# A change to a kernel

A Trainium2 kernel in Tile. Each change is traced through the code before it is run; then its result is given, and at the end why.

## The inputs

From the reference program:

~~~python
D_MODEL = 1024
BATCH = 1
SEQ = 1024
DEPTH = 2
DEC_BATCH = 8
DEC_SEQ = 1
PAST_LEN = 4096
PAGE_SIZE = 128
D_MIX = 2 * D_MODEL
ATT_HEADS = 8
ATT_KV_HEADS = 2
ATT_GROUP = ATT_HEADS // ATT_KV_HEADS
ATT_HEAD_DIM = 64
ATT_WIDTH = ATT_HEADS * ATT_HEAD_DIM
ATT_KV_WIDTH = ATT_KV_HEADS * ATT_HEAD_DIM
ATT_SCALE = ATT_HEAD_DIM ** -0.5
WINDOW = 128
ROPE_THETA = 500000.0
ROPE_DIM = ATT_HEAD_DIM // 4
LRU_WIDTH = 3 * D_MIX // 8
LRU_BLOCKS = 8
LRU_BLOCK = LRU_WIDTH // LRU_BLOCKS
LRU_C = 8.0
CONV_W = 4
SSD_WIDTH = D_MIX - ATT_WIDTH - LRU_WIDTH
SSD_HEAD_DIM = 64
SSD_HEADS = SSD_WIDTH // SSD_HEAD_DIM
SSD_GROUPS = 2
SSD_HPG = SSD_HEADS // SSD_GROUPS
SSD_STATE = 128
SSD_CHUNK = 128
SSD_CONV_CH = SSD_WIDTH + 2 * SSD_GROUPS * SSD_STATE
SPLIT_SIZES = (ATT_WIDTH, ATT_KV_WIDTH, ATT_KV_WIDTH, ATT_WIDTH,
               LRU_WIDTH, LRU_WIDTH,
               SSD_WIDTH, SSD_CONV_CH, SSD_HEADS)
D_IN_PROJ = int(sum(SPLIT_SIZES))
NORM_EPS = 1e-5
~~~

The reference program's inputs, by name, type and shape:

~~~text
x_prompt: float32 [1, 1024, 1024]
x_sample: float32 [8, 1, 1024]
cache_swa_k: float32 [2, 8, 128, 2, 64]
cache_swa_v: float32 [2, 8, 128, 2, 64]
state_lru_conv: float32 [2, 8, 3, 768]
state_lru_h: float32 [2, 8, 768]
state_ssd_conv: float32 [2, 8, 3, 1280]
state_ssd_h: float32 [2, 8, 12, 64, 128]
w_in: float32 [2, 1024, 4876]
w_out: float32 [2, 2048, 1024]
att_sinks: float32 [2, 8]
lru_conv_w: float32 [2, 4, 768]
lru_conv_b: float32 [2, 768]
lru_wa: float32 [2, 8, 96, 96]
lru_ba: float32 [2, 768]
lru_wx: float32 [2, 8, 96, 96]
lru_bx: float32 [2, 768]
lru_lambda: float32 [2, 768]
ssd_conv_w: float32 [2, 4, 1280]
ssd_conv_b: float32 [2, 1280]
ssd_dt_bias: float32 [2, 12]
ssd_a_log: float32 [2, 12]
ssd_d: float32 [2, 12]
ssd_norm_g: float32 [2, 768]
ln_g: float32 [2, 1024]
ln_b: float32 [2, 1024]
~~~

## The kernel

This version passes the check below. Parts that the changes do not touch are left out, as marked.

~~~python
import math
from contextlib import ExitStack
import numpy as np
import concourse.bass as bass
import concourse.tile as tile
from concourse import mybir
from concourse.masks import make_identity
from concourse._compat import with_exitstack
F32 = mybir.dt.float32
F32R = mybir.dt.float32r
AF = mybir.ActivationFunctionType
ALU = mybir.AluOpType
AX = mybir.AxisListType
P = 128
LAYERS = 2
T = 1024
DM = 1024
NS = 8
HALF = 512
WMAX = HALF + NS
WIN = 128
HEADS = 8
SHEADS = 12
ALPHA = (2.0 * LAYERS) ** 0.25
EPS = 1e-5
PAST = 4096
BIG = 1e30
B_K, B_V, B_Q, B_GA, B_XL, B_GL, B_Z, B_XBC = 0, 1, 2, 6, 10, 16, 22, 28
LS = 41
SS = 29
NH = 5
NS2 = 4
NE = 5
NU = 9
NQ = 3
ND = 4
NA = 3
NC = 3
YA = 1
YR = 3
DR = 1
@with_exitstack
def tile_trunk(ctx, tc, outs, x_t, cache_k, cache_v, st_lru_conv, st_ssd_conv, st_ssd_h, w_in, w_dt, w_out,
               gates_w, ssd_cols, lru_cols, ln_cols, ssd_d, att_sinks, sinks_s, ssd_dt_bias, ssd_a_log, ln_g, ln_b,
               rope_cos, rope_sin):
    (y_prompt, y_sample, p_swa_k, p_swa_v, p_lru_conv, p_lru_h, p_ssd_conv, p_ssd_h,
     s_swa_k, s_swa_v, s_lru_conv, s_lru_h, s_ssd_conv, s_ssd_h) = outs
    nc = tc.nc
    V, S, G, PE = nc.vector, nc.scalar, nc.gpsimd, nc.tensor
    dma = nc.sync.dma_start
    cp = ctx.enter_context(tc.tile_pool(name="cp", bufs=1))
    wp = ctx.enter_context(tc.tile_pool(name="wp", bufs=2))
    up = ctx.enter_context(tc.tile_pool(name="up", bufs=NU))
    wk = ctx.enter_context(tc.tile_pool(name="wk", bufs=1))
    dp = ctx.enter_context(tc.tile_pool(name="dp", bufs=2, space=bass.MemoryType.DRAM))
    ipp = ctx.enter_context(tc.tile_pool(name="ipp", bufs=2, space=bass.MemoryType.PSUM))
    mmp = ctx.enter_context(tc.tile_pool(name="mmp", bufs=4, space=bass.MemoryType.PSUM))
    def ip_tile():
        return ipp.tile([P, 2, 512], F32, tag="ip", name="ip")
    def mm_tile():
        return mmp.tile([P, 512], F32, tag="mm", name="mm")
    def u_tile(dt=F32):
        return up.tile([P, 4, WMAX], dt, tag="u", name="u")
    def ctile(shape, name, dt=F32):
        return cp.tile(shape, dt, tag=name, name=name)
    def wtile(shape, tag, bufs=1, dt=F32):
        return wk.tile(shape, dt, tag=tag, name=tag, bufs=bufs)
    def bview(src, off, dims):
        return bass.AP(tensor=src.tensor, offset=src.offset + off, ap=dims)
    ident = ctile([P, P], "ident")
    make_identity(nc, ident)
    tri = ctile([P, P], "tri")
    ones = ctile([P, P], "ones")
    amask = ctile([P, 256], "amask")
    bsel = ctile([64, NS], "bsel")
    eps_t = ctile([P, 2], "eps_t")
    swp = ctile([P, WMAX], "swp")
    turn = [0]
    gw = ctile([96, 2, 4, 96], "gw")
    key_h = [ctile([P, P + HALF], f"kh{v}", F32R) for v in range(2)]
    key_l = [ctile([P, P + HALF], f"kl{v}", F32R) for v in range(2)]
    vtok = ctile([P, 5, P], "vtok")
    sink_bc = ctile([P, LAYERS, HEADS], "sink_bc")
    sink_s = ctile([64, LAYERS], "sink_s")
    dtb_bc = ctile([P, LAYERS, SHEADS], "dtb_bc")
    a_bc = ctile([P, LAYERS, SHEADS], "a_bc")
    dcol = ctile([P, LAYERS, 6], "dcol")
    lru_p = ctile([P, 6, LAYERS * LS], "lru_p")
    ssd_p = ctile([P, 10, LAYERS * SS], "ssd_p")
    ln_p = ctile([P, 8, 2 * LAYERS], "ln_p")
    n4sp = ctile([P, 6 * LAYERS], "n4sp")
    p2sp = ctile([P, 6 * LAYERS], "p2sp")
    halo_l = ctile([P, 6, 3], "halo_l")
    halo_s = ctile([P, 10, 3], "halo_s")
    hl_last = ctile([P, 6], "hl_last")
    last_l = ctile([P, 11, 6], "last_l")
    last_s = ctile([P, 11, 10], "last_s")
    last_h = ctile([P, 9, 6], "last_h")
    wdt = ctile([P, LAYERS, 8, 24], "wdt", F32R)
    sel = ctile([24, SHEADS], "sel")
    hst = [ctile([P, 384], f"hst{g}") for g in range(2)]
    def prepare_attention():
        G.memset(amask, 0.0)
        G.affine_select(out=amask[:, 0:128], in_=amask[:, 0:128], compare_op=ALU.is_ge, fill=BIG, base=0,
                        pattern=[[1, P]], channel_multiplier=-1)
        G.affine_select(out=amask[:, 128:256], in_=amask[:, 128:256], compare_op=ALU.is_ge, fill=BIG, base=0,
                        pattern=[[-1, P]], channel_multiplier=1)
        for t in key_h:
            S.activation(t[:, :P], ident, AF.Copy, scale=0.0)
        for t in key_l:
            for c in range(5):
                S.activation(t[:, c * P:(c + 1) * P], ident, AF.Copy, scale=0.0)
        G.memset(swp, 0.0)
        dma(sink_bc, bview(att_sinks, 0, [[0, P], [HEADS, LAYERS], [1, HEADS]]))
        V.tensor_scalar(sink_bc, sink_bc, -1.0, None, op0=ALU.mult)
    def prepare_steps():
        raw = wtile([P, LAYERS, 8, SHEADS], "sd", ND)
        dma(raw, w_dt)
        for l in range(LAYERS):
            S.activation(wdt[:, l, :, 0:12], raw[:, l], AF.Copy)
            V.tensor_tensor(wdt[:, l, :, 12:24], raw[:, l], wdt[:, l, :, 0:12].bitcast(F32), ALU.subtract)
        V.tensor_tensor(sel, ident[:24, 0:12], ident[:24, 12:24], ALU.add)
    def prepare_sample():
        G.memset(bsel, 1.0)
        G.affine_select(out=bsel, in_=bsel, compare_op=ALU.is_ge, fill=0.0, base=0,
                        pattern=[[-HEADS, NS]], channel_multiplier=1)
        G.affine_select(out=bsel, in_=bsel, compare_op=ALU.is_ge, fill=0.0, base=HEADS - 1,
                        pattern=[[HEADS, NS]], channel_multiplier=-1)
        dma(sink_s, sinks_s)
    def softplus(out, v, t, n):
        e, w, q, s = t
        S.activation(e, v, AF.Abs)
        S.activation(e, e, AF.Exp, scale=-1.0)
        V.tensor_scalar(w, e, 2.0, None, op0=ALU.add)
        V.reciprocal(w, w)
        V.tensor_tensor(w, w, e, ALU.mult)
        V.tensor_tensor(q, w, w, ALU.mult)
        V.tensor_scalar(s, q, 1.0 / 17.0, None, op0=ALU.mult)
        for c in (15, 13, 11, 9, 7, 5, 3):
            V.scalar_tensor_tensor(s, s, 1.0 / c, q, op0=ALU.add, op1=ALU.mult)
        V.scalar_tensor_tensor(s, s, 1.0, w, op0=ALU.add, op1=ALU.mult)
        V.tensor_scalar(e, v, 0.0, None, op0=ALU.max)
        V.scalar_tensor_tensor(out, s, 2.0, e, op0=ALU.mult, op1=ALU.add)
    def prepare_ssd():
        dma(ssd_p, ssd_cols)
        dma(dcol, ssd_d)
        for l in range(LAYERS):
            o = l * SS + 24
            V.tensor_scalar(ssd_p[:, :, o:o + 5], ssd_p[:, :, o:o + 5], 0.5, None, op0=ALU.mult)
        G.memset(tri, 1.0)
        G.affine_select(out=tri, in_=tri, compare_op=ALU.is_ge, fill=0.0, base=0,
                        pattern=[[1, P]], channel_multiplier=-1)
        G.memset(ones, 1.0)
        G.memset(eps_t[:, 0:1], EPS)
        G.memset(eps_t[:, 1:2], 4.0 * EPS)
        dma(dtb_bc, bview(ssd_dt_bias, 0, [[0, P], [SHEADS, LAYERS], [1, SHEADS]]))
        dma(a_bc, bview(ssd_a_log, 0, [[0, P], [SHEADS, LAYERS], [1, SHEADS]]))
        S.activation(a_bc, a_bc, AF.Exp)
        V.tensor_scalar(a_bc, a_bc, -1.0, None, op0=ALU.mult)
    def prepare_lru():
        dma(lru_p, lru_cols)
        spt = ctile([P, 5, 6 * LAYERS], "spt")
        lam = ctile([P, 6 * LAYERS], "lam")
        for l in range(LAYERS):
            o = l * LS + 37
            V.tensor_scalar(lru_p[:, :, o:o + 2], lru_p[:, :, o:o + 2], 0.5, None, op0=ALU.mult)
            V.tensor_scalar(lam[:, 6 * l:6 * l + 6], lru_p[:, :, l * LS + 39], -1.0, None, op0=ALU.mult)
        softplus(spt[:, 4, :], lam, [spt[:, i, :] for i in range(4)], 12)
        V.tensor_scalar(n4sp, spt[:, 4, :], -4.0, None, op0=ALU.mult)
        V.tensor_scalar(p2sp, spt[:, 4, :], 2.0, None, op0=ALU.mult)
    tasks = []
    def spawn(stream, gen, delay=2):
        tasks.append([delay, stream, gen])
    def pump():
        for t in list(tasks):
            t[0] -= 1
            if t[0] <= 0:
                try:
                    t[0] = next(t[2])
                except StopIteration:
                    tasks.remove(t)
    def drain(*streams):
        while any(t[1] in streams for t in tasks):
            pump()
    def split(dh, dl, src):
        S.activation(dh, src, AF.Copy)
        G.tensor_tensor(dl, src, dh.bitcast(F32), ALU.subtract)
    def load_split(dh, dl, src, raw=None):
        raw = dl.bitcast(F32) if raw is None else raw
        dma(raw, src)
        S.activation(dh, raw, AF.Copy)
        V.tensor_tensor(dl, raw, dh.bitcast(F32), ALU.subtract)
    class W8:
        def __init__(self, src, nk, m):
            self.h = wp.tile([P, 1024], F32R, tag="wh", name="wh")
            self.l = wp.tile([P, 1024], F32R, tag="wl", name="wl")
            for i in range(2):
                cs = slice(512 * i, 512 * i + 512)
                raw = wp.tile([P, 512], F32, tag="wraw", name="wraw", bufs=3)
                dma(raw, src[:, cs])
                split(self.h[:, cs], self.l[:, cs], raw)
            self.h, self.l = (a.rearrange("p (k m) -> p k m", k=nk) for a in (self.h, self.l))
    queue, loaded = [], []
    def load_weights():
        while queue and len(loaded) < 2:
            k, a = queue.pop(0)
            loaded.append((k, W8(*a)))
    def weights(key):
        load_weights()
        k, w = loaded.pop(0)
        assert k == key
        return w
    def queue_in(l, block):
        queue.append(((l, block), (w_in[l, block], 8, P)))
    def queue_out(l, g, op):
        queue.append(((l, g, op), (w_out[l, g, op], 4, 256)))
    def mac3(out, wh, wl, xh, xl, first, last):
        PE.matmul(out, wh, xh, start=first, stop=False)
        PE.matmul(out, wh, xl, start=False, stop=False)
        PE.matmul(out, wl, xh, start=False, stop=last)
    def conv_tile(g, i):
        return 3 * g + i if i < 3 else 6 + 2 * (i - 3) + g
    def ssd_block(g, i):
        return B_XBC + conv_tile(g, i) if i < 5 else B_Z + 3 * g + i - 5
    def project(l, x, W, block):
        w = weights((l, block))
        ps = ip_tile()
        for c, (k0, k1) in (((0, (0, 4)), (0, (4, 8))) if W == HALF else ((0, (0, 8)), (1, (0, 8)))):
            pump()
            out, cs = pc(ps, W, c)
            for k in range(k0, k1):
                mac3(out, w.h[:, k, :], w.l[:, k, :], x[0][k // 4][:, k % 4, cs], x[1][k // 4][:, k % 4, cs],
                     k == 0, k == 7)
        return ps
    def chunks(W):
        return [slice(0, W)] if W == HALF else [slice(0, W // 2), slice(W // 2, W)]
    def pc(ps, W, c):
        if W == HALF:
            return ps[:, 0, :], slice(0, W)
        n = W // 2
        return ps[:, c, :n], slice(c * n, (c + 1) * n)
    def pv(ps, W, m=P):
        if W == HALF:
            return ps[:m, 0, :].rearrange("p (c n) -> p c n", c=2)
        return ps[:m, :, :W // 2]
    def sv(ap, W):
        return ap.rearrange("p (c n) -> p c n", c=2)
    def gate_silu(ps, W, out):
        th = wtile([P, WMAX], "ev", NE)
        S.activation(sv(th[:, :W], W), pv(ps, W), AF.Tanh, scale=0.5)
        V.scalar_tensor_tensor(sv(out, W), sv(th[:, :W], W), 1.0, pv(ps, W), op0=ALU.add, op1=ALU.mult)
    def conv(ps, half, W, prm, wo, so, halo, out, last):
        raw = wtile([P, WMAX + 3], "ev", NE)
        S.activation(sv(raw[:, 3:3 + W], W), pv(ps, W), AF.Copy)
        if half == 0:
            G.memset(raw[:, 0:3], 0.0)
            G.tensor_copy(halo, raw[:, HALF:HALF + 3])
        else:
            G.tensor_copy(raw[:, 0:3], halo)
        V.tensor_scalar(out, raw[:, 3:3 + W], prm[:, wo + 3:wo + 4], prm[:, wo + 4:wo + 5],
                        op0=ALU.mult, op1=ALU.add)
        for t in range(3):
            V.scalar_tensor_tensor(out[:, :HALF], raw[:, t:t + HALF], prm[:, wo + t:wo + t + 1],
                                   out[:, :HALF], op0=ALU.mult, op1=ALU.add)
            if half:
                V.scalar_tensor_tensor(out[:, HALF:], prm[:, so + t:so + t + 22:3],
                                       prm[:, wo + t:wo + t + 1], out[:, HALF:], op0=ALU.mult, op1=ALU.add)
        if half:
            G.tensor_copy(last, raw[:, HALF:HALF + 11])
    def rows_out(src, m, dsts):
        pt = mm_tile()
        PE.transpose(pt[:m, :P], src, ident)
        so = wtile([P, P], "q", NC)
        V.tensor_copy(so[:m], pt[:m, :P])
        for a, b, d in dsts:
            dma(d, so[a:b])
        return
        yield
    xd = {(0, half): x_t[:, half * HALF:(half + 1) * HALF + NS * half] for half in range(2)}
    def x_rows(l, half):
        xd[l, half] = dp.tile([DM, WMAX], F32, tag=f"xd{half}", name="xd")
        return xd[l, half]
    def new_x():
        return [[u_tile(F32R) for _ in range(2)] for _ in range(2)]
    def load_x(l, half, x):
        W = HALF + NS * half
        for k in range(8):
            raw = None if l else wtile([P, WMAX], "hb", NH)[:, :W]
            load_split(x[0][k // 4][:, k % 4, :W], x[1][k // 4][:, k % 4, :W], xd[l, half][k * P:(k + 1) * P, :W],
                       raw)
    def lru_project(st, l, half, x, j, what):
        W = HALF + NS * half
        if what == 0:
            xc = st["xc", j] = u_tile()
        else:
            gt = st["gt", j] = u_tile()
        for i in range(3):
            t = 3 * j + i
            if what == 0:
                ps = project(l, x, W, B_XL + t)
                conv(ps, half, W, lru_p[:, t, :], l * LS + 32, l * LS, halo_l[:, t, :], xc[:, i, :W],
                     last_l[:, :, t])
                dma(xc[32 * i:32 * i + 32, 3, :W], xc[96:P, i, :W])
# ... lines 304 to 307 left out
            else:
                ps = project(l, x, W, B_GL + t)
                gate_silu(ps, W, gt[:, i, :W])
            st["lru", j, what, i] = True
    def lru_stream(st, l, half, mixrows):
        W = HALF + NS * half
        n = W // 2
        o = l * LS
        for j in range(2):
# ... lines 317 to 321 left out
            for i in range(3):
# ... lines 323 to 327 left out
                for gi, dst in ((0, r), (1, ig)):
                    for cs in chunks(W):
                        ps = mm_tile()
                        n = cs.stop - cs.start
                        for k, c0, c1 in ((i, 0, 64), (i, 64, 96), (3, 96, P)):
                            b0 = c0 if k < 3 else 32 * i
                            PE.matmul(ps[c0:c1, :n], gw[:, gi, k, b0:b0 + c1 - c0], xc[:96, k, cs],
                                      start=True, stop=True, skip_group_check=True)
                        S.activation(dst[:, cs], ps[:, :n], AF.Tanh, scale=0.5,
                                     bias=lru_p[:, t, o + 37 + gi:o + 38 + gi])
                t2, sq = wtile([P, WMAX], "hb", NH), wtile([P, WMAX], "hb", NH)
                r, ig, t2, sq = (a[:, :W] for a in (r, ig, t2, sq))
                tt = 6 * l + t
                S.activation(t2, r, AF.Tanh, scale=p2sp[:, tt:tt + 1], bias=p2sp[:, tt:tt + 1])
                S.activation(r, r, AF.Exp, scale=n4sp[:, tt:tt + 1], bias=n4sp[:, tt:tt + 1])
                S.activation(sq, t2, AF.Sqrt)
                V.scalar_tensor_tensor(t2, r, 1.0, t2, op0=ALU.add, op1=ALU.mult)
# ... lines 345 to 363 left out
    def ssd_steps(st, l, half, x):
        W = HALF + NS * half
# ... lines 366 to 373 left out
        dtr = wtile([24, WMAX], "ev", NE)
        S.activation(sv(dtr[:, :W], W), pv(ps, W, 24), AF.Copy)
        def rest():
            pt = mm_tile()
            for b in range(4):
                PE.matmul(pt[:, b * 12:b * 12 + 12], dtr[:, b * P:(b + 1) * P], sel, start=True, stop=True)
            if half:
                PE.matmul(pt[:NS, 48:60], dtr[:, HALF:W], sel, start=True, stop=True)
            nd = 48 + 12 * half
            dv = wtile([P, 60], "dv")
# ... lines 384 to 398 left out
            pc = mm_tile()
            PE.matmul(pc[:, 0:48], tri, da[:, :48], start=True, stop=True)
            PE.matmul(pc[:, 64:112], ones, da[:, :48], start=True, stop=True)
            acs = st["acs"] = wtile([P, 48], "acs")
            V.tensor_copy(acs, pc[:, 0:48])
            cd = st["cd"] = wtile([P, 48], "cd")
            S.activation(cd, pc[:, 64:112], AF.Exp)
            dd = st["dd"] = wtile([P, 48], "dd")
            V.tensor_tensor(dd, pc[:, 64:112], acs, ALU.subtract)
            S.activation(dd, dd, AF.Exp)
            V.tensor_tensor(dd, dd, dt[:, :48], ALU.mult)
            yield 1
            pa = mm_tile()
            PE.transpose(pa[:48, :P], acs, ident)
            acsT = wtile([48, P], "q", NC)
            V.tensor_copy(acsT, pa[:48, :P])
            acsd = st["acsd"] = dp.tile([48, P], F32, tag="acsd", name="acsd")
            dma(acsd, acsT)
            st["steps"] = True
        spawn("ssd", rest())
    def ssd_project(st, l, half, x, g, i):
        W = HALF + NS * half
# ... lines 421 to 437 left out
        else:
            ps = project(l, x, W, ssd_block(g, i))
            gate_silu(ps, W, st["zc", g][:, i - 5, :W])
        st["ssd", g, i] = True
    def ssd_stream(st, l, half, mixrows):
        W = HALF + NS * half
# ... lines 444 to 460 left out
        def block(g, b):
# ... lines 462 to 470 left out
            for i in range(4):
                PE.transpose(pt[:, i * P:(i + 1) * P], xb[:, i, cs], ident)
            xdt = wtile([P, 6, 64], "sd", ND)
            x3 = pt[:, :384].rearrange("p (e d) -> p e d", e=6)
# ... lines 475 to 477 left out
            btok = wtile([P, P], "q", NC)
            S.activation(btok, pt[:, 384:512], AF.Copy)
            pcb = mm_tile()
            PE.matmul(pcb[:, :P], xb[:, 3, cs], zc[:, 3, cs], start=True, stop=True)
            cbm = wtile([P, P], "q", NC)
            V.tensor_tensor(cbm, pcb[:, :P], tri, ALU.mult)
# ... lines 484 to 489 left out
            for e in range(6):
                ac = acr[e // 3][:, e % 3, :]
                V.tensor_scalar(ac, ac, acs[:, eb + e:eb + e + 1], 0.0, op0=ALU.subtract, op1=ALU.min)
            for i in range(2):
                S.activation(acr[i], acr[i], AF.Exp)
                V.tensor_tensor(acr[i], acr[i], cbm[:, None, :].to_broadcast([P, 3, P]), ALU.mult)
            yield 2
            pst = mm_tile()
            PE.matmul(pst[:, :384], btok, xdd.rearrange("p e d -> p (e d)"), start=True, stop=True)
            py = mm_tile()
            for i in range(3):
                for last in range(zero, 2):
                    for e in range(2 * i, 2 * i + 2):
                        PE.matmul(py[64 * (e % 2):64 * (e % 2) + 64, i * P:(i + 1) * P],
                                  xdt[:, e, :] if last else hst[g][:, 64 * e:64 * e + 64],
                                  (acr if last else cq)[e // 3][:, e % 3, :],
                                  start=last == zero, stop=last == 1, skip_group_check=True)
            if zero:
                V.tensor_copy(hst[g], pst[:, :384])
# ... lines 509 to 513 left out
        def sample(g):
            dt, da, xb, zc = st["dt"], st["da"], st["xb", g], st["zc", g]
            cs = slice(HALF, WMAX)
            pt = mm_tile()
            PE.transpose(pt[:NS, :P], xb[:, 3, cs], ident)
            PE.transpose(pt[:NS, P:2 * P], zc[:, 3, cs], ident)
            bcr = wtile([NS, 2 * P], "bcr")
            V.tensor_copy(bcr, pt[:NS, :2 * P])
            bcd = dp.tile([NS, 2 * P], F32, tag="bcd", name="bcd")
            dma(bcd, bcr)
            eda = wtile([NS, 12], "eda")
            S.activation(eda, da[:NS, 48:60], AF.Exp)
            reps = []
            for q, src in enumerate((dt[:NS, 48:60], eda)):
                reps.append(wtile([NS, 6, 64], "sd", ND))
                V.tensor_copy(reps[q], src[:, 6 * g:6 * g + 6, None].to_broadcast([NS, 6, 64]))
            yield 1
            pe = mm_tile()
            for q in range(2):
                for t in range(3):
                    c = (q * 3 + t) * 8
                    PE.matmul(pe[:, c:c + 8], reps[q][:, 2 * t:2 * t + 2, :].rearrange("b e p -> b (e p)"),
                              ident[:NS, :NS], start=True, stop=True)
            dcols = wtile([P, 2, 3, NS], "dcols")
            V.tensor_copy(dcols.rearrange("p a b c -> p (a b c)"), pe[:, :48])
            V.tensor_tensor(dcols[:, 0], dcols[:, 0], xb[:, 0:3, cs], ALU.mult)
            ysum = wtile([P, 3, NS], "ysum")
            heads = slice(6 * g, 6 * g + 6)
            for b in range(NS):
                if b % 2 == 0:
                    bb = wtile([P, 2, 2, P], "bb", 2)
                    dma(bb, bview(bcd, b * 2 * P, [[0, P], [1, 4 * P]]))
                h0, u = wtile([P, 3, P], "h0", 2), wtile([P, 3, P], "sd", ND)
                dma(h0, st_ssd_h[l, b, heads].rearrange("(t e) p n -> (e p) t n", e=2))
                for t in range(3):
                    S.activation(u[:, t, :], bb[:, b % 2, 0, :], AF.Copy, scale=dcols[:, 0, t, b:b + 1])
                G.tensor_tensor(h0, h0, dcols[:, 1, :, b:b + 1].to_broadcast([P, 3, P]), ALU.mult)
                G.tensor_tensor(h0, h0, u, ALU.add)
                dma(s_ssd_h[l, b, heads].rearrange("(t e) p n -> (e p) t n", e=2), h0)
                for t in range(3):
                    V.tensor_tensor_reduce(u[:, t, :], bb[:, b % 2, 1, :], h0[:, t, :], 1.0, 0.0,
                                           op0=ALU.mult, op1=ALU.add, accum_out=ysum[:, t, b:b + 1])
                yield 1
            finish(g, cs, NS, ysum)
        def final_state(g):
            for i in range(3):
                pt = mm_tile()
                PE.transpose(pt[:, :P], hst[g][:, i * P:(i + 1) * P], ident)
                ho = wtile([P, P], "q", NC)
                S.activation(ho, pt[:, :P], AF.Copy)
                e = 6 * g + 2 * i
                dma(p_ssd_h[l, 0, e:e + 2].rearrange("e p n -> (e p) n"), ho)
                yield 1
        for g in range(2):
            while "steps" not in st or ("ssd", g, 7) not in st:
                yield 1
            if half:
                spawn("ssd_sub", sample(g))
            for b in range(4):
                spawn("ssd_sub", block(g, b))
                yield 4
            if half:
                spawn("tail", final_state(g))
        yield 1
        while any(t[1] == "ssd_sub" for t in tasks):
            yield 1
        for cs in chunks(W):
            pm = mm_tile()
            n = cs.stop - cs.start
            PE.matmul(pm[:, :n], ones, ssq[:, cs], start=True, stop=True)
            S.activation(ssq[:, cs], pm[:, :n], AF.Sqrt, scale=1.0 / 768.0, bias=eps_t[:, 1:2])
        V.reciprocal(ssq[:, :W], ssq[:, :W])
        for t in range(6):
            g, i = divmod(t, 3)
            zt = st["zc", g][:, i, :W]
            V.scalar_tensor_tensor(zt, zt, lru_p[:, t, l * LS + 40:l * LS + 41], ssq[:, :W],
                                   op0=ALU.mult, op1=ALU.mult)
            dma(mixrows(10 + t)[:, :W], zt)
    PAIR = (slice(0, 64), slice(64, 128))
    def rope(W, ps, scale, st, done):
        q = wtile([P, WMAX], "ev", NE)
        S.activation(sv(q[:, :W], W), pv(ps, W), AF.Copy)
        tmp = (swp, st["tab"][:, 3, :])[turn[0] % 2]
        turn[0] += 1
        cost, sint = st["tab"][:, 0, :], st["tab"][:, 1, :]
        def rest():
            for r in range(0, P, 64):
                dma(tmp[r:r + 8, :W], q[r + 8:r + 16, :W])
                dma(tmp[r + 8:r + 16, :W], q[r:r + 8, :W])
            yield YR
            V.scalar_tensor_tensor(tmp[:, :W], tmp[:, :W], scale, sint[:, :W], op0=ALU.mult, op1=ALU.mult)
            V.scalar_tensor_tensor(q[:, :W], q[:, :W], scale, cost[:, :W], op0=ALU.mult, op1=ALU.mult)
            G.tensor_tensor(q[:, :W], q[:, :W], tmp[:, :W], ALU.add)
            done(q)
        spawn("att", rest(), DR)
    def attention_kv(st, l, half, x):
        W = HALF + NS * half
        tab = st["tab"] = u_tile()
        dma(tab[:, 0, :W], rope_cos[:, half * HALF:half * HALF + W])
        dma(tab[:, 1, :W], rope_sin[:, half * HALF:half * HALF + W])
        G.memset(tab[:, 3, :], 0.0)
        vT = tab[:, 2, :]
        ps = project(l, x, W, B_K)
        if half:
            for t in (*key_h, *key_l):
                S.activation(t[:, :P], t[:, HALF:HALF + P].bitcast(F32), AF.Copy)
            G.tensor_copy(vtok[:, 0, :], vtok[:, 4, :])
        def keys(k):
            cs = slice(P, P + HALF)
            for v in range(2):
                for r in PAIR:
                    S.activation(key_h[v][r, cs], k[PAIR[v], :HALF], AF.Copy)
                r = PAIR[v]
                V.tensor_tensor(key_l[v][r, cs], k[r, :HALF], key_h[v][r, cs].bitcast(F32), ALU.subtract)
            if half:
                st["k_last"] = wtile([P, P + NS], "k_last")
                G.tensor_copy(st["k_last"], k[:, HALF - P:W])
            st["k"] = True
        rope(W, ps, 1.0, st, keys)
        ps = project(l, x, W, B_V)
        S.activation(sv(vT[:, :W], W), pv(ps, W), AF.Copy)
        def rest():
            pt = mm_tile()
            for b in range(4):
                PE.transpose(pt[:, b * P:(b + 1) * P], vT[:, b * P:(b + 1) * P], ident)
            V.tensor_copy(vtok[:, 1:5, :].rearrange("p a b -> p (a b)"), pt)
            st["v"] = True
            return
            yield
        spawn("att", rest())
        if half:
            st["qs"] = wtile([P, NS, 8], "qs")
            G.memset(st["qs"], 0.0)
            st["gas"] = wtile([P, 4, NS], "gas")
    def attention_q(st, l, half, x, g):
        W = HALF + NS * half
        ps = project(l, x, W, B_Q + g)
        qa = st["qg", g] = [wtile([P, HALF], "qa", 2 * NQ, F32R) for _ in range(2)]
        def queries(q):
            for v in range(2):
                r = PAIR[v]
                S.activation(qa[v][r], q[r, :HALF], AF.Copy)
                V.tensor_tensor(qa[v][PAIR[1 - v]], q[r, :HALF], qa[v][r].bitcast(F32), ALU.subtract)
            if half:
                for v in range(2):
                    G.tensor_copy(st["qs"][PAIR[v], :, 4 * v + g], q[PAIR[v], HALF:W])
            st["q", g] = True
        rope(W, ps, -0.125, st, queries)
        ps = project(l, x, W, B_GA + g)
        ga = st["ga", g] = wtile([P, WMAX], "ga", NQ)
        gate_silu(ps, W, ga[:, :W])
        st["g", g] = True
    def attention_stream(st, l, half, mixrows, mixd0):
        W = HALF + NS * half
        def block(g, b, qa, ga):
            first = half == 0 and b == 0
            nk = P if first else 2 * P
            nkh = nk // P
            cs = slice(b * P, (b + 1) * P)
            mask = amask[:, 2 * P - nk:]
            mx = wtile([P, 2], "mx", 3)
            den = wtile([P, 2], "den", 3)
            s = wtile([P, 2, 2 * P + 1], "sp", NS2)
            ps = mm_tile()
            ks = slice(b * P, (b + 2) * P)
            for v in range(2):
                pq = ps[:, 2 * P * v:2 * P * v + 2 * P]
                PE.matmul(pq, qa[v][:, cs], key_h[v][:, ks], start=True, stop=False)
                PE.matmul(pq, qa[v][:, cs], key_l[v][:, ks], start=False, stop=True)
            V.tensor_copy(s[:, :, nk], sink_bc[:, l, g:g + 5:4])
            for kv in range(2):
                V.tensor_tensor_reduce(s[:, kv, :nk], ps[:, (2 * kv + 2) * P - nk:(2 * kv + 2) * P], mask, 1.0,
                                       s[:, kv, nk:nk + 1], op0=ALU.add, op1=ALU.min,
                                       accum_out=mx[:, kv:kv + 1])
            for kv in range(2):
                S.activation(s[:, kv, :nk + 1], s[:, kv, :nk + 1], AF.Exp, scale=-1.0, bias=mx[:, kv:kv + 1],
                             accum_out=den[:, kv:kv + 1])
            V.reciprocal(den, den)
            V.tensor_scalar(s[:, 0, :nk], s[:, 0, :nk], den[:, 0:1], None, op0=ALU.mult)
            S.activation(s[:, 1, :nk], s[:, 1, :nk], AF.Copy, scale=den[:, 1:2])
            yield 3
            pp = mm_tile()
            for kv in range(2):
                for kh in range(nkh):
                    c = (kv * nkh + kh) * P
                    PE.transpose(pp[:, c:c + P], s[:, kv, kh * P:(kh + 1) * P], ident)
            pT = wtile([P, 4 * P], "sp", NS2)
            if b % 2:
                V.tensor_copy(pT[:, :2 * nk], pp[:, :2 * nk])
            else:
                S.activation(pT[:, :2 * nk], pp[:, :2 * nk], AF.Copy)
            yield 1
            po = mm_tile()
            for kh in range(nkh):
                for kv in range(2):
                    c = (kv * nkh + kh) * P
                    PE.matmul(po[kv * 64:(kv + 1) * 64, :P], vtok[:, b + kh + (2 - nkh), kv * 64:(kv + 1) * 64],
                              pT[:, c:c + P], start=kh == 0, stop=kh == nkh - 1, skip_group_check=True)
            V.scalar_tensor_tensor(ga[:, cs], po[:, :P], 0.5, ga[:, cs], op0=ALU.mult, op1=ALU.mult)
            if b == 3:
                yield YA
                S.dma_start(mixrows(g)[:, :HALF], ga[:, :HALF])
        def keys_out():
            pt = mm_tile()
            ko = wtile([P, P], "q", NC)
            PE.transpose(pt[:, :P], st["k_last"][:, :P], ident)
            V.tensor_copy(ko, pt[:, :P])
            dma(p_swa_k[l, 0].rearrange("w h d -> w (h d)"), ko)
            dma(p_swa_v[l, 0].rearrange("w h d -> w (h d)"), vtok[:, 4, :])
            return
            yield
        for g in range(4):
            while not ("k" in st and "v" in st and ("q", g) in st and ("g", g) in st):
                yield 1
            qa, ga = st["qg", g], st["ga", g]
            if half:
                G.tensor_copy(st["gas"][:, g, :], ga[:, HALF:W])
            for b in range(4):
                spawn("att", block(g, b, qa, ga))
                yield 2
        if half:
            spawn("att", keys_out())
            spawn("att", attention_sample(l, st["qs"], st["k_last"][:, P:], st["tab"][:, 2, :], st["gas"], mixd0))
    def attention_sample(l, qs, kn, vT, gas, mixd0):
        kv = u_tile().rearrange("p a b -> p (a b)")
        kc, vc = (kv[:, i * NS * P:(i + 1) * NS * P].rearrange("p (b d) -> p b d", b=NS) for i in range(2))
        dma(kc, cache_k[l].rearrange("b w h d -> w b (h d)"))
        dma(vc, cache_v[l].rearrange("b w h d -> w b (h d)"))
        vn = vT[:, HALF:WMAX]
        prod = wtile([P, NS, 8], "prod")
        V.tensor_tensor(prod, qs, kn[:, :, None].to_broadcast([P, NS, 8]), ALU.mult)
        yield 2
        pt = mm_tile()
        PE.transpose(pt[:NS, :P], kn, ident)
        PE.transpose(pt[:NS, P:2 * P], vn, ident)
        kvn = wtile([NS, 2, P], "kvn")
        V.tensor_copy(kvn.rearrange("p a b -> p (a b)"), pt[:NS, :2 * P])
        dma(s_swa_k[l, :, WIN - 1].rearrange("b h d -> b (h d)"), kvn[:, 0, :])
        dma(s_swa_v[l, :, WIN - 1].rearrange("b h d -> b (h d)"), kvn[:, 1, :])
        kcT = []
        for i in range(2):
            kcT.append(wtile([P, 4, P], "sp", NS2))
            pk = mm_tile()
            for b in range(4):
                PE.transpose(pk[:, b * P:(b + 1) * P], kc[:, 4 * i + b, :], ident)
            S.activation(kcT[i].rearrange("p a b -> p (a b)"), pk, AF.Copy)
        yield 1
        sT = wtile([P, 64], "sT")
        pst = mm_tile()
        for b in range(NS):
            PE.matmul(pst[:, b * 8:b * 8 + 8], kcT[b // 4][:, b % 4, :], qs[:, b, :], start=True, stop=True)
        V.tensor_copy(sT, pst[:, :64])
        yield 1
        psc = mm_tile()
        PE.transpose(psc[:64, :P], sT, ident)
        PE.matmul(psc[:64, P:P + 1], prod.rearrange("p a b -> p (a b)"), ones[:, 0:1], start=True, stop=True)
        m = wtile([64, 4], "sm")
        V.tensor_reduce(m[:, 0:1], psc[:64, :P + 1], axis=AX.X, op=ALU.min)
        V.tensor_scalar(m[:, 3:4], sink_s[:, l:l + 1], -1.0, None, op0=ALU.mult)
        V.tensor_tensor(m[:, 0:1], m[:, 0:1], m[:, 3:4], ALU.min)
        pr = wtile([64, P + 1], "spr")
        S.activation(pr, psc[:64, :P + 1], AF.Exp, scale=-1.0, bias=m[:, 0:1], accum_out=m[:, 1:2])
        S.activation(m[:, 2:3], sink_s[:, l:l + 1], AF.Exp, bias=m[:, 0:1])
        V.tensor_tensor(m[:, 1:2], m[:, 1:2], m[:, 2:3], ALU.add)
        V.tensor_scalar(m[:, 1:2], m[:, 1:2], 2.0, None, op0=ALU.mult)
        V.reciprocal(m[:, 1:2], m[:, 1:2])
        V.tensor_scalar(pr, pr, m[:, 1:2], None, op0=ALU.mult)
        dg = wtile([64, 64], "dg")
        V.tensor_scalar(dg, ident[:64, :64], pr[:, P:P + 1], None, op0=ALU.mult)
        yield 2
        pd = mm_tile()
        PE.matmul(pd[:NS, :64], bsel, dg, start=True, stop=True)
        PE.transpose(pd[:, 64:128], pr[:, :P], ident[:64, :64])
        d8 = wtile([NS, 64], "d8")
        V.tensor_copy(d8, pd[:NS, :64])
# ... lines 789 to 791 left out
        po = mm_tile()
        PE.matmul(po[:, :64], kvn[:, 1, :], d8, start=True, stop=False)
        for b in range(NS):
            PE.matmul(po[:, 8 * b:8 * b + 8], vc[:, b, :], pTs[:, 8 * b:8 * b + 8], start=False, stop=b == NS - 1)
        for h in range(2):
            r = slice(64 * h, 64 * h + 64)
            V.tensor_tensor(gas[r], po[r, :64].rearrange("p (b h g) -> p h g b", b=NS, h=2)[:, h], gas[r], ALU.mult)
        dma(mixd0[:, HALF:WMAX].rearrange("(g p) w -> p g w", p=P), gas)
    def load_mix(half, mixd, g):
        W = HALF + NS * half
        mh, ml = u_tile(F32R), u_tile(F32R)
        for k in range(4):
            load_split(mh[:, k, :W], ml[:, k, :W], mixd[g][k * P:(k + 1) * P, :W])
        return mh, ml
    GROUPS = ((0, ("att",)), (3, ("ssd", "ssd_sub")), (1, ("lru",)), (2, ()))
    def out_proj(l, half, mixd, load_next, first):
        W = HALF + NS * half
# ... lines 809 to 840 left out
    def norm(l, half, r):
        W = HALF + NS * half
        n = W // 2
        def col_sum(src):
            s0, s1 = wtile([P, WMAX], "hb", NH), wtile([P, WMAX], "hb", NH)
            V.tensor_reduce(s0[:, :W], src(0).rearrange("p k w -> p w k"), axis=AX.X, op=ALU.add)
            V.tensor_reduce(s1[:, :W], src(1).rearrange("p k w -> p w k"), axis=AX.X, op=ALU.add)
            V.tensor_tensor(s0[:, :W], s0[:, :W], s1[:, :W], ALU.add)
            return s0
        def over_partitions(s0, evac):
            for cs in chunks(W):
                pm = mm_tile()
                n = cs.stop - cs.start
                PE.matmul(pm[:, :n], ones, s0[:, cs], start=True, stop=True)
                evac(cs, pm[:, :n])
        def square(i):
            q = u_tile()
            S.activation(q[:, :, :W], r[i][:, :, :W], AF.Square)
            return q[:, :, :W]
        s0 = col_sum(lambda i: r[i][:, :, :W])
        yield 3
        mean = wtile([P, WMAX], "hb", NH)
        over_partitions(s0, lambda cs, ps: S.activation(mean[:, cs], ps, AF.Copy, scale=1.0 / DM))
        for i in range(2):
            V.tensor_tensor(r[i][:, :, :W], r[i][:, :, :W], mean[:, None, :W].to_broadcast([P, 4, W]), ALU.subtract)
        s0 = col_sum(square)
        yield 5
        rstd = wtile([P, WMAX], "hb", NH)
        over_partitions(s0, lambda cs, ps: S.activation(rstd[:, cs], ps, AF.Sqrt, scale=1.0 / DM,
                                                        bias=eps_t[:, 0:1]))
        V.reciprocal(rstd[:, :W], rstd[:, :W])
# ... lines 872 to 880 left out
    def norm_last(half, r, blocks):
# ... lines 882 to 885 left out
        for b in blocks:
# ... lines 887 to 891 left out
            for h in range(2):
                ps = mm_tile()
                for k in range(4):
                    PE.transpose(ps[:m, k * P:(k + 1) * P], r[h][:, k, cs], ident)
                S.activation(y[:, 512 * h:512 * h + 512], ps[:m], AF.Copy, accum_out=t[:, h:h + 1])
            V.tensor_scalar(t[:, 2:3], t[:, 0:1], t[:, 1:2], -1.0 / DM, op0=ALU.add, op1=ALU.mult)
            S.activation(z, y, AF.Square, bias=t[:, 2:3], accum_out=t[:, 3:4])
            S.activation(t[:, 4:5], t[:, 3:4], AF.Sqrt, scale=1.0 / DM, bias=eps_t[:m, 0:1])
            V.scalar_tensor_tensor(y, y, t[:, 2:3], gb[:m, 0:DM], op0=ALU.add, op1=ALU.mult)
            V.reciprocal(t[:, 5:6], t[:, 4:5])
# ... lines 902 to 908 left out
    def step(l, half, x, load_next):
        mixd = [dp.tile([512, WMAX], F32, tag=f"mix{g}", name="mixd") for g in range(4)]
        def mixrows(k):
            return mixd[k // 4][(k % 4) * P:(k % 4) * P + P, :]
# ... lines 913 to 971 left out
        def load_next():
            if i + 1 < len(steps):
                nxt.extend(new_x())
                if i:
                    drain("norm")
                load_x(*steps[i + 1], nxt)
# ... lines 978 to 984 left out
_IN_PLACE = {'cache_k': 'cache_swa_k', 'cache_v': 'cache_swa_v', 'st_ssd_conv': 'state_ssd_conv', 'st_ssd_h': 'state_ssd_h', 'att_sinks': 'att_sinks',
             'ssd_dt_bias': 'ssd_dt_bias', 'ssd_a_log': 'ssd_a_log', 'ln_g': 'ln_g', 'ln_b': 'ln_b'}
_OUTS = [((1, 1024, 1024), 'float32'), ((8, 1, 1024), 'float32'),
# ... lines 988 to 993 left out
def _rope_tables():
    f = np.float32
    inv = np.power(f(500000.0), -np.arange(8, dtype=f) / f(8)).astype(f)
    pos = np.concatenate([np.arange(T), np.full(NS, PAST)]).astype(f)
    ang = (pos[None, :] * inv[:, None]).astype(f).astype(np.float64)
    cos = np.ones((P, T + NS), f)
    sin = np.zeros((P, T + NS), f)
    for b in (0, 64):
        for d in range(16):
            cos[b + d] = np.cos(ang[d % 8])
            sin[b + d] = np.sin(ang[d % 8]) * (1.0 if d >= 8 else -1.0)
    return cos, sin
def _lru_order():
    return np.concatenate([np.r_[384 * j + 96 * i:384 * j + 96 * i + 96, 384 * j + 288 + 32 * i:384 * j + 320 + 32 * i]
                           for j in range(2) for i in range(3)])
def _layout(inputs):
    a = {k: np.asarray(v) for k, v in inputs.items()}
    L = LAYERS
    lru = _lru_order()
    def by_channel(*rows):
        m = np.concatenate(rows, axis=1)
        return m.reshape(-1, m.shape[2] // P, P).transpose(2, 1, 0)
# ... lines 1016 to 1023 left out
    given = {
# ... lines 1025 to 1033 left out
        'sinks_s': np.tile(a['att_sinks'].T, (NS, 1)),
# ... lines 1035 to 1039 left out
def _restore(outs):
    back = np.argsort(_lru_order())
    return tuple(o[..., back] if i in (4, 5, 10, 11) else o for i, o in enumerate(outs))
def kernel(**inputs):
# ... lines 1044 to 1047 left out
    from concourse.bass_utils import run_bass_kernel_spmd as _run
    nc = _bacc.Bacc("TRN2", target_bir_lowering=False, num_devices=1)
    arrays, ins, outs = {}, {}, []
    for name, a in _layout(inputs).items():
        arrays[f"in_{name}_dram"] = a
        ins[name] = nc.dram_tensor(f"in_{name}_dram", a.shape, _mybir.dt.from_np(a.dtype), kind="ExternalInput").ap()
    for i, (shape, dtype) in enumerate(_OUTS):
        dt = _mybir.dt.from_np(_np.dtype(dtype))
        outs.append(nc.dram_tensor(f"out_{i}_dram", shape, dt, kind="ExternalOutput").ap())
    with _tile.TileContext(nc, schedule_with_timeline_sim=True) as tc:
        tile_trunk(tc, outs, **ins)
    r = _run(nc, [arrays], core_ids=[0])
    return _restore([r.results[0][f"out_{i}_dram"] for i in range(len(_OUTS))])
~~~

## The check

Each version is built for the chip and then run in the instruction-level simulator with its race detector on. The run must end, and the outputs must be finite and agree with the reference within bounds. A version can fail by a data race, a semaphore race, a deadlock, NaN or inf, wrong values, a read of memory that it has not written, or a refusal by the build. The simulator fills memory that was never written with NaN and refuses most reads of bytes that still belong to an earlier tile. Tile gives a tile its slot at its first write; tiles of one tag take their slots in the order in which the code first writes them, while other ready work may be reordered; a deadlock over slots is found when the kernel is built.

## Change 1, to the kernel above

~~~diff
--- before.py
+++ after.py
@@ -31,11 +31,12 @@
 NH = 5
 NS2 = 4
 NE = 5
-NU = 9
-NQ = 3
+NU = 10
+NQ = 2
 ND = 4
 NA = 3
 NC = 3
+HW = 50
 YA = 1
 YR = 3
 DR = 1
@@ -78,7 +79,7 @@
     turn = [0]
     gw = ctile([96, 2, 4, 96], "gw")
     key_h = [ctile([P, P + HALF], f"kh{v}", F32R) for v in range(2)]
-    key_l = [ctile([P, P + HALF], f"kl{v}", F32R) for v in range(2)]
+    key_l = ctile([P, P + HALF], "kl", F32R)
     vtok = ctile([P, 5, P], "vtok")
     sink_bc = ctile([P, LAYERS, HEADS], "sink_bc")
     sink_s = ctile([64, LAYERS], "sink_s")
@@ -105,11 +106,8 @@
                         pattern=[[1, P]], channel_multiplier=-1)
         G.affine_select(out=amask[:, 128:256], in_=amask[:, 128:256], compare_op=ALU.is_ge, fill=BIG, base=0,
                         pattern=[[-1, P]], channel_multiplier=1)
-        for t in key_h:
+        for t in (*key_h, key_l):
             S.activation(t[:, :P], ident, AF.Copy, scale=0.0)
-        for t in key_l:
-            for c in range(5):
-                S.activation(t[:, c * P:(c + 1) * P], ident, AF.Copy, scale=0.0)
         G.memset(swp, 0.0)
         dma(sink_bc, bview(att_sinks, 0, [[0, P], [HEADS, LAYERS], [1, HEADS]]))
         V.tensor_scalar(sink_bc, sink_bc, -1.0, None, op0=ALU.mult)
@@ -197,8 +195,9 @@
             for i in range(2):
                 cs = slice(512 * i, 512 * i + 512)
                 raw = wp.tile([P, 512], F32, tag="wraw", name="wraw", bufs=3)
-                dma(raw, src[:, cs])
-                split(self.h[:, cs], self.l[:, cs], raw)
+                with tc.high_priority(HW):
+                    dma(raw, src[:, cs])
+                    split(self.h[:, cs], self.l[:, cs], raw)
             self.h, self.l = (a.rearrange("p (k m) -> p k m", k=nk) for a in (self.h, self.l))
     queue, loaded = [], []
     def load_weights():
@@ -615,7 +614,7 @@
         vT = tab[:, 2, :]
         ps = project(l, x, W, B_K)
         if half:
-            for t in (*key_h, *key_l):
+            for t in (*key_h, key_l):
                 S.activation(t[:, :P], t[:, HALF:HALF + P].bitcast(F32), AF.Copy)
             G.tensor_copy(vtok[:, 0, :], vtok[:, 4, :])
         def keys(k):
@@ -624,7 +623,7 @@
                 for r in PAIR:
                     S.activation(key_h[v][r, cs], k[PAIR[v], :HALF], AF.Copy)
                 r = PAIR[v]
-                V.tensor_tensor(key_l[v][r, cs], k[r, :HALF], key_h[v][r, cs].bitcast(F32), ALU.subtract)
+                V.tensor_tensor(key_l[r, cs], k[r, :HALF], key_h[v][r, cs].bitcast(F32), ALU.subtract)
             if half:
                 st["k_last"] = wtile([P, P + NS], "k_last")
                 G.tensor_copy(st["k_last"], k[:, HALF - P:W])
@@ -679,7 +678,7 @@
             for v in range(2):
                 pq = ps[:, 2 * P * v:2 * P * v + 2 * P]
                 PE.matmul(pq, qa[v][:, cs], key_h[v][:, ks], start=True, stop=False)
-                PE.matmul(pq, qa[v][:, cs], key_l[v][:, ks], start=False, stop=True)
+                PE.matmul(pq, qa[v][PAIR[v], cs], key_l[PAIR[v], ks], start=False, stop=True)
             V.tensor_copy(s[:, :, nk], sink_bc[:, l, g:g + 5:4])
             for kv in range(2):
                 V.tensor_tensor_reduce(s[:, kv, :nk], ps[:, (2 * kv + 2) * P - nk:(2 * kv + 2) * P], mask, 1.0,
~~~

### Trace

1. The hunks in order.
- Constants: `NU` 9 to 10 (tag "u"), `NQ` 3 to 2 (tag "qa" 6 to 4 slots, "ga" 3 to 2), new `HW = 50`.
- `key_l`: two [128, 640] F32R tiles become one, tag "kl".
- `prepare_attention`: only `key_l[:, :P]` is zeroed; the five-chunk zeroing goes.
- `W8`: load and `split` wrapped in `tc.high_priority(HW)`; tags "wraw", "wh", "wl".
- `attention_kv`: halo copy over three tiles instead of four.
- `keys`: the low part goes to `key_l[r, cs]`.
- `block`: the second score matmul contracts over 64 partitions, `PAIR[v]`, into `pq` of the "mm" tile `ps`.

2. SBUF space, per partition. One "u" slot: 4 × 520 × 4 = 8320 B added. One `key_l` tile: 640 × 4 = 2560 B removed. Two "qa" slots: 2 × 512 × 4 = 4096 B removed. One "ga" slot: 520 × 4 = 2080 B removed. Net 8320 − 8736 = −416 B. The total does not grow.

3. Is any byte of `key_l` read before it is written? Prepare writes all 128 rows of columns 0..127. `keys` writes `key_l[r, cs]` with `cs = slice(P, P + HALF)`, columns 128..639: rows 0..63 at v = 0, rows 64..127 at v = 1. Together the tile is full.
The reads use `ks = slice(b * P, (b + 2) * P)`: b = 0 gives 0..255, b = 1 gives 128..383, b = 3 gives 384..639. Blocks are spawned only after `"k" in st`, which `keys` sets as its last line. At half 1 the copy `t[:, :P] <- t[:, HALF:HALF + P]` reads columns 512..639, all rows, written by `keys` of half 0. The removed zeroing covered the off-half rows of each old tile, and no such rows exist now. It carried only writes and no wait another tile relied on.

4. Are the values the same? `qa[v][PAIR[v]]` holds the high part of q, the other half the low part. `key_h[v]` holds the high key of kv head v in both halves, so the first matmul gives (qh + ql)·kh over 128 rows. The old second matmul had kl in rows `PAIR[v]` and zeros elsewhere, giving qh·kl. The new one takes `qa[v][PAIR[v], cs]` against `key_l[PAIR[v], ks]`, which is qh·kl directly. `k[r] − key_h[v][r]` with r = `PAIR[v]` is the same expression as before. At layer 1, half 0, columns 0..127 hold stale finite keys, and `first` makes the reduce read only the upper 128 columns of each `pq`. The arithmetic is unchanged.

5. Is the new matmul legal? Both operands are F32R in SBUF and start at the same partition, 0 for v = 0 and 64 for v = 1. K = 64, M = 128, N = 256 fp32, 1 KiB within one bank. The Trainium skill, "TensorE: Matmul & The Clock Gate", requires the row tile position to match the operands' start partition, at 0, 32, 64 or 96; 0 and 64 satisfy it.

6. Written-bits in the bank of `ps` ([128, 512] fp32, one 2 KiB bank). Order on PE: M1 v0 K = 128 start, columns 0..255; M2 v0 K = 64 rows 0..63 accumulate; M3 v1 K = 128 start, columns 256..511; M4 v1 K = 64 rows 64..127 accumulate. M3 clears the bank's bits after group v0 has ended, and the data stays. M2 and M4 find their bits set by M1 and M3 on all four quadrants. The sums are right if the writes do not overlap in time.

7. Can two TensorE writes from different row tiles hit this bank at once? The Trainium skill, "PSUM — Partial Sum Buffer", states that different row tiles may not access one bank at the same time, that software must synchronise them, and that two such writes of one tiling mode were measured to collide. Queue order alone is all two TensorE instructions get under Tile. M2 (row tile 0, 64 rows) and M4 (row tile 64, 64 rows) are such a pair: same bank, all four quadrants, no semaphore between them. This hazard is new; before, all four were K = 128.
Between them stands M3, which uses all 128 array rows. It shares rows 0..63 with M2 and rows 64..127 with M4. The tensor page states that matmuls start and end in program order, and that concurrency arises between matmuls in distinct row groups. M3 conflicts with both, so M4 follows M3, which follows M2. The pairs M1–M2, M2–M3 and M3–M4 overlap in rows. Whether a full-array matmul counts as a different row tile from a 64-row one, the Trainium skill does not say. M4 and the next block's matmuls go to another "mm" tile, another bank while both are live. The physical overlap is closed by M3; a stricter reading by the detector remains a risk.

8. Slots of "qa" (4) and "ga" (2). Each g takes two "qa" tiles, first written in `queries`, and one "ga", first written in `gate_silu`. g = 0 and g = 1 fill all slots. g = 2 needs the slots of g = 0: "qa" frees after the score matmuls of blocks (0, 0..3), "ga" after `S.dma_start(mixrows(g)[:, :HALF], ga[:, :HALF])` in block (0, 3). g = 3 waits likewise on g = 1.
While `gate_silu` of g = 2 waits, it holds one "ip" tile (2 slots) and one "ev" tile (5 slots); `queries` holds another "ev". Blocks of g = 0 need "mm", "sp", "mx" and "den", none of which those waiting writes hold. A cycle would need earlier-written "mm" or "sp" users to depend on a projection stuck behind "ip". The pacing that decides this is in `step`, whose lines are left out. The printed lines show no cycle.

9. `NU = 10` gives "u" one more slot, which removes waits and adds none. Every "u" tile is still written before use by unchanged lines.

10. `tc.high_priority(HW)` moves the weight DMA, the ScalarE copy and the GpSimd subtract earlier among ready work. The data edges raw → `self.h` → `self.l` and the slot release of "wraw" (3), "wh", "wl" (2) are Tile's semaphores and are untouched. First writes per tag keep code order. The Trainium skill does not say what this call accepts; the printed lines give no ground for a refusal.

11. Weighing. Space shrinks, `key_l` is fully written before each read, and the values equal the old ones. No fault is certain. The possible ones, in the order they would be met: a slot deadlock at build from `NQ = 2`, not shown by the printed lines; then a bank conflict between M2 and M4. The riskiest new access is `PE.matmul(pq, qa[v][PAIR[v], cs], key_l[PAIR[v], ks], ...)`, closed by the full-array `PE.matmul(pq, qa[v][:, cs], key_h[v][:, ks], start=True, stop=False)` of v = 1 that lies between the two row tiles. The version is expected to pass.

Verdict before the run: it passes the check (chance of passing: 60 in 100).

### Result

The version failed with a data race.

~~~text
PsumBankConflict: PSUM bank conflict (core 0): PE WRITE(mm_551) and the earlier PE WRITE(mm_551) both use PSUM bank 4, partitions 0-31, and nothing orders them: the earlier instruction is PE instruction #173 and engine PE is only synchronized with PE instructions through #134. PSUM collision: two Tensor Engine matmuls from different row tiles (stationary operands at SBUF partitions 0 and 64, tiling mode 64x128) write the same PSUM bank quadrant (partitions 0-127 and 0-127) without ordering. The PE array runs different row tiles of one tiling mode concurrently; on trn2 this is NRT error 1004 (PSUM_COLLISION) at 4 or more fp32 columns per matmul and silently wrong sums at 1-2 columns.
Prior Instruction I-553 :  PE Matmult out=[dt.float32@mm_551_set:[[512, 128], [1, 256]]] in=[dt.float32r@kl_89_set:[[640, 64], [1, 256]], dt.float32r@qa_373_set:[[512, 64], [1, 128]]] start_tensor_calc=False stop_tensor_calc=True tile_size=(64, 128) tile_position=(0, 0) 
Current Instruction I-555 :  PE Matmult out=[dt.float32@mm_551_set+256:[[512, 128], [1, 256]]] in=[dt.float32r@kl_89_set+40960:[[640, 64], [1, 256]], dt.float32r@qa_374_set+32768:[[512, 64], [1, 128]]] start_tensor_calc=False stop_tensor_calc=True tile_size=(64, 128) tile_position=(64, 0)  update:S[PE_49]+=4
~~~

## Trying a fix

Step 7 names this pair: I-553 and I-555 are its M2 and M4, row tiles 0 and 64 in mode 64x128, writing PSUM bank 4, with PE synchronized only through #134. Its closure by M3 fails, since queue order is no ordering. A repair needs one bank per row tile.

~~~diff
--- before.py
+++ after.py
@@ -674,13 +674,13 @@
             den = wtile([P, 2], "den", 3)
             s = wtile([P, 2, 2 * P + 1], "sp", NS2)
-            ps = mm_tile()
+            ps = [mm_tile() for _ in range(2)]
             ks = slice(b * P, (b + 2) * P)
             for v in range(2):
-                pq = ps[:, 2 * P * v:2 * P * v + 2 * P]
+                pq = ps[v][:, :2 * P]
                 PE.matmul(pq, qa[v][:, cs], key_h[v][:, ks], start=True, stop=False)
                 PE.matmul(pq, qa[v][PAIR[v], cs], key_l[PAIR[v], ks], start=False, stop=True)
             V.tensor_copy(s[:, :, nk], sink_bc[:, l, g:g + 5:4])
             for kv in range(2):
-                V.tensor_tensor_reduce(s[:, kv, :nk], ps[:, (2 * kv + 2) * P - nk:(2 * kv + 2) * P], mask, 1.0,
+                V.tensor_tensor_reduce(s[:, kv, :nk], ps[kv][:, 2 * P - nk:2 * P], mask, 1.0,
                                        s[:, kv, nk:nk + 1], op0=ALU.add, op1=ALU.min,
                                        accum_out=mx[:, kv:kv + 1])
~~~

Two live "mm" tiles occupy different banks, and a later user of either slot waits for the VectorE reduce that read it. The reduce slices keep the same keys. PSUM stays at eight banks, but a block now holds two of four "mm" slots, both released before its first yield; `pst` and `py` already need two. Left-out holders of "mm" and later unsimulated instructions remain the risk, a modest one. Chance of passing: 84 in 100.

The patched version passed the check.

The run confirms that separate `mm_tile()` banks for v = 0 and v = 1 clear the conflict and that no slot deadlock follows; the patched version was not run on a chip. The patch cures the fault and keeps every line of the change. It gives up one more "mm" slot per score phase, which other work could have used. One bank per row tile is not the only repair, as the try had it: contracting the second matmul over 128 rows with zero-padded low keys, as before the change, would also do, but that takes back the merging of the two `key_l` tiles. Nor is queue order worthless in general: it is enough between matmuls of one row tile, and falls short only across row tiles.

## Why change 1 failed

The deciding rule is in the Trainium skill, "PSUM — Partial Sum Buffer": different row tiles must not access one bank at once, and software must synchronise them. Before the change, zero rows in each `key_l[v]` let all four matmuls contract over 128 rows, in one row tile. On trn2 such an overlap gives error 1004 at 256 columns; whether the intervening full-array matmul keeps the writes apart on a chip was not tried.

The trace in hindsight. Step 7 found the exact pair and quoted the rule, then closed it with "The physical overlap is closed by M3". It assumed that a full-array matmul between two row tiles orders their PSUM writes. The step had itself recorded "no semaphore between them", and the rule asks software for synchronisation. Two 64-row writes from different row tiles going into `pq` slices of one `mm_tile()` were enough to forecast the data race.

Step 11 named this matmul as the riskiest new access, but repeated the closure and so expected a pass despite a conflict present in every block. The slot deadlock that it put first did not occur: the failing version was built, and the patched version passed with `NQ = 2` and two score tiles per block.

To carry over. When a change narrows matmul contractions so that their operands lie in different row tiles, such as slices starting at partitions 0 and 64, check whether those row tiles write the same PSUM bank in the same 32-partition quadrant. If they do, and both matmuls are of one tiling mode, queue order or a full-array matmul between them does not count as synchronisation for the check.
